# A change to a kernel

A Trainium2 kernel in raw Bass. Each change is traced through the code before it is run; then its result is given, and at the end why.

## The inputs

From the reference program:

~~~python
D_MODEL = 1024
BATCH = 1
SEQ = 256
DEPTH = 2
GRID_W = 64
CTX_LEN = 256
N_MIXERS = 4
ALPHA = (2 * DEPTH) ** 0.25
BETA = (8 * DEPTH) ** -0.25
LN_EPS = 1e-5
SHORT_CONV = 3
MOD_CHUNKS = 6
HY_ORDER = 2
HY_BANDS = 8
HY_EMB = 1 + 2 * HY_BANDS
HY_FILTER_W = 64
HY_TARGET = 1e-2
HY_FAST = 0.3
HY_SLOW = 1.5
RW_HEAD = 64
RW_HEADS = D_MODEL // RW_HEAD
RW_DECAY_LORA = 64
RW_AAA_LORA = 64
RW_GATE_LORA = 160
RW_GN_EPS = 64e-5
SSD_INNER = 2 * D_MODEL
SSD_HEAD = 64
SSD_HEADS = SSD_INNER // SSD_HEAD
SSD_STATE = 128
SSD_GROUPS = 4
SSD_CHUNK = 64
GDN_HEAD = 128
GDN_QK_HEADS = D_MODEL // GDN_HEAD
GDN_V_HEADS = 2 * GDN_QK_HEADS
GDN_CHUNK = 64
FFN_DENSE = 2816
N_EXPERTS = 8
TOP_K = 2
FFN_EXPERT = 3584
F32 = jnp.float32
kernel_name = 'hybrid_hyena_rwkv7_ssd_gdn_moe_trunk'
~~~

The reference program's inputs, by name, type and shape:

~~~text
x: float32 [1, 256, 1024]
c: float32 [1, 1024]
ctx: float32 [1, 256, 1024]
c_ctx: float32 [1024]
mod_w: float32 [2, 1024, 6144]
mod_b: float32 [2, 6144]
ln_g: float32 [2, 2, 1024]
ln_b: float32 [2, 2, 1024]
hy_w_in: float32 [1024, 3072]
hy_b_in: float32 [3072]
hy_conv_w: float32 [3, 3072]
hy_conv_b: float32 [3072]
hy_f_w1: float32 [17, 64]
hy_f_b1: float32 [64]
hy_f_w2: float32 [64, 64]
hy_f_b2: float32 [64]
hy_f_freq: float32 [2, 64]
hy_f_w3: float32 [64, 4096]
hy_decay: float32 [4, 1024]
hy_skip: float32 [2, 1024]
hy_w_out: float32 [1024, 1024]
hy_b_out: float32 [1024]
rw_mu: float32 [6, 1024]
rw_w_rkv: float32 [3, 1024, 1024]
rw_w0: float32 [2, 1024]
rw_w1: float32 [2, 1024, 64]
rw_w2: float32 [2, 64, 1024]
rw_a0: float32 [2, 1024]
rw_a1: float32 [2, 1024, 64]
rw_a2: float32 [2, 64, 1024]
rw_g1: float32 [1024, 160]
rw_g2: float32 [160, 1024]
rw_k_k: float32 [1024]
rw_k_a: float32 [1024]
rw_r_k: float32 [16, 64]
rw_lnx_g: float32 [1024]
rw_lnx_b: float32 [1024]
rw_w_out: float32 [1024, 1024]
ssd_w_in: float32 [1024, 5184]
ssd_conv_w: float32 [3, 3072]
ssd_conv_b: float32 [3072]
ssd_dt_bias: float32 [2, 32]
ssd_A_log: float32 [2, 32]
ssd_d_skip: float32 [32]
ssd_norm_g: float32 [2048]
ssd_w_out: float32 [2048, 1024]
gdn_w_in: float32 [1024, 6208]
gdn_conv_w: float32 [3, 4096]
gdn_dt_bias: float32 [2, 16]
gdn_A_log: float32 [2, 16]
gdn_norm_g: float32 [128]
gdn_w_out: float32 [2048, 1024]
ffn_w13: float32 [1, 1024, 5632]
ffn_w2: float32 [1, 2816, 1024]
moe_router: float32 [1, 1024, 8]
moe_w13: float32 [1, 8, 1024, 7168]
moe_w2: float32 [1, 8, 3584, 1024]
~~~

## The kernel

This version passes the check below. Parts that the changes do not touch are left out, as marked.

~~~python
from contextlib import ExitStack
import math
import numpy as np
import concourse.bass as bass
from concourse import mybir
F32 = mybir.dt.float32
F32R = mybir.dt.float32r
I32 = mybir.dt.int32
U32 = mybir.dt.uint32
ALU = mybir.AluOpType
ACT = mybir.ActivationFunctionType
AXX = mybir.AxisListType.X
P = 128
D = 1024
KT = D // P
SEQ = 256
T = 2 * SEQ
NB = T // P
# ... lines 19 to 23 left out
HY_W = 64
# ... lines 25 to 31 left out
N_EXP = 8
FE = 3584
EC = 4
EW = FE // EC
EH = EW // 2
EF = EW // P
LEVELS = (2, 4, 8, 16)
ARENA = 53000
# ... lines 40 to 44 left out
ROWS = {}
def _rows():
    for tile, names in enumerate([
        [("mod_b0", 48), ("mod_b1", 48)],
# ... lines 49 to 55 stand in the diff
            ROWS[name] = (tile, at, n)
# ... lines 57 to 63 stand in the diff
    ident = np.eye(P)
    mean = np.full((P, P), 1.0 / D)
    same_head = (i[:, None] // HN == i[None, :] // HN).astype(f64)
    common = np.concatenate([ident, mean, same_head, same_head / HN, np.ones((P, P)),
                             np.tile(np.arange(N_EXP), (P, 1)), i[:, None] < i[None, :], np.tile(i, (P, 1))], 1)
    L = SEQ
# ... lines 70 to 72 left out
    folded = np.concatenate([i, L - 1 - i])
    ang = ang[:, folded]
    fwd = np.concatenate([np.cos(ang), -np.sin(ang)], 1)
    fwd = fwd.reshape(2, P, 2 * L).transpose(1, 0, 2).reshape(P, -1)
# ... lines 77 to 82 left out
    negt = -t01.reshape(2, P).T
    notfirst = (i > 0).astype(f64)[:, None]
# ... lines 85 to 154 left out
    last = EC - 1
# ... lines 156 to 178 left out
        self.eng, self.sem, self.n = eng, sem, 0
# ... lines 180 to 183 left out
class Ring:
    def __init__(self, eng, loaded):
        self.eng, self.loaded, self.n, self.it16, self.free = eng, loaded, 0, 0, {}
    def slot_to_load(self, done):
        slot, self.n = self.n % RN, self.n + 1
        if slot in self.free:
            self.eng.wait_ge(*self.free[slot])
        self.free[slot] = done
        return slot
# ... lines 193 to 210 left out
    def read_loop(self, chunks, body, first=0):
# ... lines 212 to 226 left out
def build(nc, a, out, consts):
    ctx = ExitStack()
    with ctx, nc.allow_non_contiguous_dma(reason="a few short columns"):
        sems = {}
        def sem(name):
            if name not in sems:
                sems[name] = ctx.enter_context(nc.semaphore(name))
            return sems[name]
        arena = ctx.enter_context(nc.sbuf_tensor("arena", [P, ARENA], F32))
        bank = [ctx.enter_context(nc.psum_tensor(f"bank{i}", [P, 512], F32)) for i in range(8)]
        at = [0]
# ... lines 238 to 241 left out
        def mark(n=None):
            if n is not None:
                at[0] = n
            return at[0]
        def sb(*shape):
            n = int(np.prod(shape))
            v = arena[:, at[0]:at[0] + n]
            at[0] += n
            assert at[0] <= ARENA, at[0]
            if len(shape) == 2:
                v = v.rearrange("p (a b) -> p a b", b=shape[1])
            if len(shape) == 3:
                v = v.rearrange("p (a b c) -> p a b c", b=shape[1], c=shape[2])
            return v
        common = sb(7 * P + N_EXP)
        expert_no = common[:, 5 * P:5 * P + N_EXP]
        before, slot_no = common[:, 5 * P + N_EXP:6 * P + N_EXP], common[:, 6 * P + N_EXP:]
        ident, meanm, heads1, heads64, ones = (common[:, P * j:P * (j + 1)] for j in range(5))
        vec = sb(4 * P)
        modv = [sb(48, 2), sb(48, 2)]
# ... lines 262 to 267 left out
        XT = sb(KT, T)
        table = mark((mark() + 7) // 8 * 8)
        sb(3400)
        ut_at = mark((mark() + 7) // 8 * 8)
        UT = sb(KT, T)
# ... lines 273 to 275 left out
        mark(table)
        fwd, inv = sb(2, T), sb(4, P)
# ... lines 278 to 284 stand in the diff
        KSP = sb(8, D)
        tmp_at = mark()
        pad = [sb(2, SEQ + 2) for _ in range(2)]
        cv = [sb(T) for _ in range(2)]
        pr_at = mark()
# ... lines 290 to 306 stand in the diff
        sq_at = mark()
        SQ = sb(KT, T)
        sil = [sb(T), sb(T)]
        rt = [sb(T), sb(T)]
        std, rstd = sb(T), sb(T)
# ... lines 312 to 368 left out
        last = mark()
# ... lines 370 to 387 left out
        mod_g, mod_b = sb(KT), sb(KT)
# ... lines 389 to 422 left out
        def mv(layer, chunk, k, s):
            return modv[layer][:, chunk * KT + k, 1 - s:2 - s]
# ... lines 425 to 427 left out
            return v[:, k, 1 - s:2 - s]
        def ln_row(name, n):
# ... lines 430 to 436 stand in the diff
            return vec[:, bass.ds(tile * P + first + i, 1)]
        def b4(b):
            return bank[b][:, :].rearrange("p (b c) -> p b c", b=4)
        def each_block(m):
            return m.unsqueeze(2).to_broadcast([P, 2, NB, m.shape[-1]])
# ... lines 442 to 450 left out
        def settle(eng):
            eng.sem_inc(sem("settled"), 1)
# ... lines 453 to 465 left out
        def skip_to(eng, steps, name, item, done=None):
# ... lines 467 to 469 left out
            eng.sem_inc(sem(steps), names.index(name) - first)
        CHUNKS = [[0, 1, 2, 3, 4, 5, 6, 7], [3, 2, 1, 0, 7, 6, 5, 4]]
        block = ctx.enter_context(nc.Block())
        w_loaded = [sem(f"w_loaded{i}") for i in range(RN)]
        up_loaded = [sem(f"up_loaded{i}") for i in range(RN)]
        @block.sync
        def _(sp):
# ... lines 477 to 487 stand in the diff
                if len(src.shape) == 3:
                    flat = src.rearrange("a b c -> (a b c)")
                load("ld_rows", rows[first:first + n, tile, :], flat.rearrange("(r p) -> r p", p=P))
# ... lines 491 to 497 stand in the diff
                w = w.rearrange("(k p) n -> p k n", p=P)
# ... lines 499 to 510 stand in the diff
            def load13(f, s):
                dst = ring[s].rearrange("p (h k n) -> p h k n", h=2, n=P)
                sp.dma_start(dst[:, 0], w13[:, :, 0, bass.ds(f * P, P)]).then_inc(w_loaded[s], 16)
                sp.dma_start(dst[:, 1], w13[:, :, 1, bass.ds(f * P, P)]).then_inc(up_loaded[s], 16)
            ld.load_loop(FT, lambda f: (sem("hidden_full"), f + 1), load13)
            w2 = a["ffn_w2"][0].rearrange("(c p) n -> p c n", p=P)
            for c in range(FT // 2):
                s = ld.slot_to_load((sem("hidden_full"), FT + c + 1) if c < FT // 2 - 1 else (sem("out_full"), 16))
# ... lines 519 to 548 left out
            with sp.Fori(0, n_passes) as p:
                with sp.Fori(0, N_EXP) as e:
                    for q, (kind, c, half) in enumerate(LOADS):
# ... lines 552 to 555 left out
                        if kind == "down":
                            src = w2[:, bass.ds(e * (FE // P) + EF * c, EF), half * 512:half * 512 + 512]
                            dst = ering[s].rearrange("p (k n) -> p k n", n=512)
                        else:
                            first = (FE if kind == "up" else 0) + c * EW
                            src = w13[:, bass.ds(e * KT + 4 * half, 4), first:first + EW]
                            dst = ering[s].rearrange("p (k n) -> p k n", n=EW)
                        sp.dma_start(dst, src).then_inc(sem(f"ew_loaded{s}"), 16)
# ... lines 564 to 570 left out
        def _(pe):
            rg = Ring(pe, w_loaded)
# ... lines 573 to 652 stand in the diff
                for k in range(2):
                    pe.wait_ge(sem("ln_square"), 8 * (n - 1) + k + 1)
# ... lines 655 to 660 left out
            def turn_v(m):
                pe.wait_ge(sem("conv_done"), m + 1)
                if m >= 2:
                    pe.wait_ge(sem("v_taken"), m - 1)
# ... lines 665 to 667 left out
            for m in range(24):
# ... lines 669 to 673 left out
                for k in range(KT):
                    last = pe.matmul(bank[m % 4][:, :], w[:, k, :], UT[:, k, :], start=(k == 0), stop=(k == KT - 1))
                last.then_inc(sem("proj_full"), 1)
# ... lines 677 to 683 stand in the diff
                half, s = g // 2 % 2, g % 2
                if g >= 4:
# ... lines 686 to 1111 left out
            for tt in range(2):
# ... lines 1113 to 1115 left out
                if tt == 0:
                    last.then_inc(sem("tok_full"), 1)
                    pe.wait_ge(sem("logits_turned"), 1)
                    for t in range(2):
                        turned = pe.transpose(bank[5][:, t * N_EXP:(t + 1) * N_EXP], logit_t[0:N_EXP, t * P:(t + 1) * P],
# ... lines 1121 to 1158 left out
            def turn_hidden(c, item):
# ... lines 1160 to 1162 left out
                spare = bank[7][:, 3 * P:4 * P]
# ... lines 1164 to 1226 left out
        def _(act):
            def load(name, dst, src):
                act.dma_start(dst, src).then_inc(sem(name), 16)
            load("ld_sine", hw1[0:HY_EMB, :], a["hy_f_w1"])
            load("ld_sine", arena[:, feats_at:table0_end], consts[1][:, feats_at - table:])
# ... lines 1232 to 1277 stand in the diff
                for j in range(4):
                    act.wait_ge(sem("ln_centred"), 8 * (n - 1) + 2 * j + 2)
                    act.activation(SQ[:, 2 * j:2 * j + 2, :], XT[:, 2 * j:2 * j + 2, :], ACT.Square)\
                        .then_inc(sem("ln_square"), 2)
            def ln_root(n, width=T):
# ... lines 1283 to 1286 left out
                act.activation(rstd[:, 0:width], std[:, 0:width], ACT.Exp, scale=-0.5).then_inc(sem("ln_rstd"), 1)
            for m in range(24):
                act.wait_ge(sem("proj_full"), m + 1)
                if m >= 2:
                    act.wait_ge(sem("conv_done"), m - 1)
                act.activation(pad[m % 2][:, :, 1:SEQ + 1], bank[m % 4][:, :].rearrange("p (s t) -> p s t", s=2),
                               ACT.Identity, bias=col("hy_b_in", m)).then_inc(sem("proj_taken"), 1)
                if 1 <= m <= KT:
                    act.wait_ge(sem("v_turned"), m)
                    act.copy(ZT[:, :, (m - 1) * P:m * P], bank[4 + (m - 1) % 2][:, :].rearrange("p (t c) -> p t c", t=NB))\
# ... lines 1297 to 1302 stand in the diff
                    act.wait_ge(sem("z_turned"), 2 * g + tt + 1)
                    act.copy(ZT[:, 2 * s + tt, half * 512:half * 512 + 512], bank[6 + tt][:, :]).then_inc(sem("z_taken"), 1)
            rw = Ring(act, w_loaded)
            rw.n = ffn_start
            def upper(f):
# ... lines 1308 to 1311 left out
                act.copy(WH[s % 2], ring[s].rearrange("p (c n) -> p c n", n=P)).then_inc(sem("ffn_high"), 1)
# ... lines 1313 to 1318 left out
            for j in range(4):
                act.wait_ge(sem("ln_scaled"), 2 * j + 2)
                for k in (2 * j, 2 * j + 1):
                    for s in range(2):
                        act.activation(UH[k // 4][:, k % 4, seg[s]], XT[:, k, seg[s]], ACT.Identity,
                                       bias=per_stream(fold_shift[0], k, s), scale=per_stream(fold_scale[0], k, s))
                for k in (2 * j, 2 * j + 1):
                    last = act.activation(UT[:, k, seg[0]], XT[:, k, seg[0]], ACT.Identity,
                                          bias=per_stream(fold_shift[0], k, 0), scale=per_stream(fold_scale[0], k, 0))
                last.then_inc(sem("u_high"), 1)
            def silu(f, j):
                act.wait_ge(sem("hidden_full"), f + 1)
                act.wait_ge(sem("sil_free"), f + 1)
                act.activation(sil[j % 2], bank[2 * ((ffn_start + j) % 2)][:, :], ACT.Silu).then_inc(sem("sil_ready"), 1)
            rw.read_loop(FT - 1, lambda f: silu(f, upper(f + 1) - 1 - ffn_start))
            silu(FT - 1, FT - 1)
            for c in range(FT // 2):
                s = rw.loaded_slot()
                act.wait_ge(sem("hidden_full"), FT + c - 1)
                act.copy(WH[s % 2], ring[s].rearrange("p (c n) -> p c n", n=P)).then_inc(sem("ffn_high"), 1)
                act.wait_ge(sem("hidden_mult"), 2 * c + 2)
                act.copy(HH[c % 2], H[:, 2 * c:2 * c + 2, :]).then_inc(sem("ffn_high"), 1)
# ... lines 1341 to 1343 left out
            def kept(dst, j, k, s=None):
                scale = mu_rest[:, j * KT + k:j * KT + k + 1]
# ... lines 1346 to 1350 left out
            for j in range(4):
                act.wait_ge(sem("ln_scaled"), 8 + 2 * j + 2)
                for k in (2 * j, 2 * j + 1):
                    for s in range(2):
                        last = act.activation(UP[:, k, s, 1:SEQ + 1], XT[:, k, seg[s]], ACT.Identity,
                                              bias=per_stream(fold_shift[1], k, s), scale=per_stream(fold_scale[1], k, s))
# ... lines 1357 to 1509 left out
            for k in range(KT):
                act.wait_ge(sem("ln_scaled"), 16 + k + 1)
                act.activation(UT[:, k, seg[1]], XT[:, k, seg[1]], ACT.Identity, bias=mod_b[:, k:k + 1],
                               scale=mod_g[:, k:k + 1]).then_inc(sem("u_ready"), 1)
# ... lines 1514 to 1519 left out
            act.activation(w12[:, :, 1:2], w12[:, :, 0:1], ACT.Exp).then_inc(sem("gap_exp"), 1)
            for tt in range(2):
                act.wait_ge(sem("tok_full"), 3 + tt)
                for h in range(2):
                    act.copy(XTOK[:, tt, h * 512:h * 512 + 512], bank[6 * tt + h][:, :]).then_inc(sem("tok_taken"), 1)
# ... lines 1525 to 1549 left out
            act.sem_inc(sem("expert_copies"), len(STEPS["expert_copies"]))
# ... lines 1551 to 1578 left out
            for tt in range(2):
# ... lines 1580 to 1582 left out
                act.wait_ge(sem("fin_square"), tt + 1)
                act.activation(stat[:, tt, 2:3], stat[:, tt, 1:2], ACT.Sqrt, bias=eps[:, 0:1], scale=1.0 / D)\
# ... lines 1585 to 1600 stand in the diff
                for s in range(2):
                    pool.tensor_scalar(XT[:, k, seg[s]], XT[:, k, seg[s]], float(ALPHA), per_stream(gate_bias, k, s),
                                       ALU.mult, ALU.add).then_inc(sem("x_scaled1"), 1)
            for g in range(8):
                for f in range(2):
                    p0, p1, p2, p3 = (pr, pr1)[f]
                    pool.wait_ge(sem("bins_mult"), 4 * g + 2 * f + 1)
                    pool.tensor_tensor(p0, p0, p1, ALU.subtract).then_inc(sem("pool_re"), 1)
# ... lines 1609 to 1613 left out
                pool.tensor_tensor(Y[:, g % 2, 1, :], pr[2], pr1[2], ALU.subtract).then_inc(sem("pool_sums"), 1)
                pool.tensor_tensor(Y[:, g % 2, 3, :], pr[2], pr1[2], ALU.add).then_inc(sem("pool_sums"), 1)
# ... lines 1616 to 1664 left out
            pool.sem_inc(sem("pair_finish"), len(STEPS["pair_finish"]))
            pool.sem_inc(sem("pair_pool"), len(STEPS["pair_pool"]) - 2)
            pool.sem_inc(sem("ahead_pool"), len(STEPS["ahead_pool"]))
# ... lines 1668 to 1688 left out
        def _(dve):
            link = Chain(dve, sem("dve_chain"))
            link(dve.memset(eps[:, 0:1], LN_EPS))
# ... lines 1692 to 1698 stand in the diff
                dve.wait_ge(sem("sine_in"), j + 1)
# ... lines 1700 to 1706 stand in the diff
                link(dve.scalar_tensor_tensor(out=arg, in0=t, scalar=-6.28125, in1=arg, op0=ALU.mult, op1=ALU.add))
# ... lines 1708 to 1754 stand in the diff
                        last = dve.tensor_scalar(UT[:, k, seg[s]], XT[:, k, seg[s]], mv(layer, first + 1, k, s),
                                                 mv(layer, first, k, s), ALU.mult, ALU.add)
                    if k % (KT // 2) == KT // 2 - 1:
                        last.then_inc(sem("u_ready"), 1)
            def fold(n, layer, first):
                scale = modv[layer][:, (first + 1) * KT:(first + 2) * KT, :]
                shift = modv[layer][:, first * KT:(first + 1) * KT, :]
                g = ln_row("ln_g", n).unsqueeze(2).to_broadcast([P, KT, 2])
                b = ln_row("ln_b", n).unsqueeze(2).to_broadcast([P, KT, 2])
                dve.tensor_tensor(fold_scale[n - 1], scale, g, ALU.mult)
                dve.tensor_scalar(kept_scale[n - 1], ln_row("ln_g", n), float(ALPHA), None, ALU.mult)
                dve.tensor_scalar(kept_shift[n - 1], ln_row("ln_b", n), float(ALPHA), None, ALU.mult)
                link(dve.tensor_tensor(fold_shift[n - 1], scale, b, ALU.mult))
                link(dve.tensor_tensor(fold_shift[n - 1], fold_shift[n - 1], shift, ALU.add))
# ... lines 1769 to 1787 left out
                        .then_inc(sem("square_pair"), 1)
                dve.wait_ge(sem("ln_centred"), 8 * n)
# ... lines 1790 to 1802 stand in the diff
            dve.tensor_scalar(mu_rest, mu, -1.0, 1.0, ALU.mult, ALU.add)
            for p_ in pad:
                link(dve.memset(p_[:, :, 0:1], 0.0))
                link(dve.memset(p_[:, :, SEQ + 1:SEQ + 2], 0.0))
            for m in range(24):
# ... lines 1808 to 1815 left out
                link(dve.scalar_tensor_tensor(out=dst, in0=pd[:, :, 0:SEQ], scalar=col("hy_conv_w", m), in1=dst,
                                              op0=ALU.mult, op1=ALU.add))
# ... lines 1818 to 1824 stand in the diff
                for f in range(2):
                    p0, p1, p2, p3 = (pr, pr1)[f]
                    re, im = bank[f][:, :], bank[2 + f][:, :]
                    kr, ki = KSP[:, 4 * n + f, cs], KSP[:, 4 * n + 2 + f, cs]
# ... lines 1829 to 1833 left out
                    dve.sem_inc(sem("bins_mult"), 1)
# ... lines 1835 to 1838 left out
                    dve.sem_inc(sem("bins_mult"), 1)
                    dve.sem_inc(sem("bins_taken"), 1)
            def real_sums(g):
# ... lines 1842 to 1844 left out
                dve.tensor_tensor(Y[:, g % 2, 0, :], pr[0], pr1[0], ALU.add).then_inc(sem("dve_sums"), 1)
                dve.tensor_tensor(Y[:, g % 2, 2, :], pr[0], pr1[0], ALU.subtract).then_inc(sem("dve_sums"), 1)
# ... lines 1847 to 1861 left out
            def lower(f, j):
                s = (ffn_start + j) % RN
                dve.wait_ge(sem("ffn_high"), f + 1)
                dve.tensor_tensor(WL[s], ring[s].rearrange("p (c n) -> p c n", n=P), WH[s % 2].bitcast(F32),
                                  ALU.subtract).then_inc(sem("ffn_low"), 1)
            lower(0, 0)
# ... lines 1868 to 1873 stand in the diff
                for k in (2 * j, 2 * j + 1):
                    last = dve.tensor_scalar(UT[:, k, seg[1]], XT[:, k, seg[1]], per_stream(fold_scale[0], k, 1),
                                             per_stream(fold_shift[0], k, 1), ALU.mult, ALU.add)
                last.then_inc(sem("u_whole"), 1)
            def u_low(j):
# ... lines 1879 to 1881 left out
                dve.tensor_tensor(UL[g][:, c:c + 2, :], UT[:, 2 * j:2 * j + 2, :], UH[g][:, c:c + 2, :].bitcast(F32),
                                  ALU.subtract).then_inc(sem("u_low"), 1)
# ... lines 1884 to 1896 left out
            def hid(f, j):
# ... lines 1898 to 1901 left out
                dve.sem_inc(sem("hidden_taken"), 1)
                dve.sem_inc(sem("sil_free"), 1)
            with_loop(dve, FT - 1, lambda f, j: (lower(f + 1, j + 1), hid(f, j)))
            hid(FT - 1, FT - 1)
            for c in range(FT // 2):
                s = (ffn_start + FT + c) % RN
                dve.wait_ge(sem("ffn_high"), FT + 2 * c + 1)
                dve.tensor_tensor(WL[s], ring[s].rearrange("p (c n) -> p c n", n=P), WH[s % 2].bitcast(F32),
                                  ALU.subtract).then_inc(sem("ffn_low"), 1)
# ... lines 1911 to 2010 left out
                dve.scalar_tensor_tensor(out=YN, in0=YN, scalar=dcol("rw_lnx_b", i), in1=BON, op0=ALU.add, op1=ALU.add)\
# ... lines 2012 to 2291 left out
def kernel(**inputs):
# ... lines 2293 to 2300 left out
    consts = []
    for n, v in enumerate(constants()):
        arrays[f"const_{n}_dram"] = v
        consts.append(nc.dram_tensor(f"const_{n}_dram", v.shape, mybir.dt.from_np(v.dtype), kind="ExternalInput").ap())
# ... lines 2305 to 2308 left out
~~~

## The check

Each version is built for the chip and then run in the instruction-level simulator with its race detector on. The run must end, and the outputs must be finite and agree with the reference within bounds. A version can fail by a data race, a semaphore race, a deadlock, NaN or inf, wrong values, a read of memory that it has not written, or a refusal by the build. The simulator fills memory that was never written with NaN and refuses most reads of bytes that still belong to an earlier tile.

## Change 1, to the kernel above

~~~diff
--- before.py
+++ after.py
@@ -49,7 +49,7 @@
         [("ln_g", 32), ("ln_b", 32), ("hy_b_in", 24), ("hy_conv_b", 24)],
         [("hy_conv_w", 72), ("hy_b_out", 8), ("rw_mu", 48)],
         [("rw_w0", 16), ("rw_a0", 16), ("rw_k_k", 8), ("rw_k_a", 8), ("rw_r_k", 8), ("rw_lnx_g", 8),
-         ("rw_lnx_b", 8), ("c", 8), ("c_ctx", 8)],
+         ("rw_lnx_b", 8)],
     ]):
         at = 0
         for name, n in names:
@@ -57,7 +57,9 @@
             at += n
     return ROWS
 _rows()
-ROW_FILL = [96, 112, 128, 88]
+ROW_FILL = [96, 112, 128, 72]
+EARLY = 3 * 4
+LATE_AT = 9
 def constants():
     f64 = np.float64
     i = np.arange(P)
@@ -278,7 +280,7 @@
         feats_at = mark()
         feats, negt, notfirst = sb(SEQ), sb(2), sb(1)
         table0_end = mark()
-        hw1, hw2, hcol = sb(HY_W), sb(HY_W), sb(4)
+        hw1, hw2, hcol, c_cols = sb(HY_W), sb(HY_W), sb(4), sb(2, KT)
         mark(work)
         X1, X2 = sb(KT, T), sb(KT, T)
         ZT = sb(NB, D)
@@ -290,17 +292,21 @@
         pr = [sb(T) for _ in range(4)]
         silu_c = sb(KT, 32)
         gate_t = sb(T)
+        cv_spare_at = mark()
         cv_spare = sb(T)
         pr1 = [*cv, gate_t, cv_spare]
-        dec = KSP[:, 4:8, :].rearrange("p a b -> p (a b)")
+        dec = KSP[:, 4:8, :].rearrange("p o (h c) -> p o h c", c=512)
         rows = KSP[:, 0:1, 0:512].rearrange("p a (r c) -> p (a r) c", c=P)
         xin = X2.rearrange("p a b -> p (a b)").rearrange("p (a b) -> p a b", b=D)
         skip = X1.rearrange("p a b -> p (a b)")[:, 0:2 * D]
         hargs = [X1[:, 4 + j, 0:SEQ] for j in range(4)]
         w3 = ZT.rearrange("p a b -> p (a b)")
-        kcs = UT.rearrange("p a b -> p (a b)").rearrange("p (s t d) -> p s t d", s=2, t=2)
+        kcs = X2.rearrange("p a b -> p (a b)").rearrange("p (s t d) -> p s t d", s=2, t=2)
         Y = UT.rearrange("p a b -> p (a b)").rearrange("p (s f d) -> p s f d", s=2, f=4)
         mod_rows = [arena[:, v:v + 6 * 256].rearrange("p (c n) -> p c n", n=256) for v in (tmp_at, pr_at)]
+        rows_late = arena[:, cv_spare_at - T:cv_spare_at + T].rearrange("p (c n) -> p c n", n=256)
+        spare = tmp_at + 3 * 256
+        win_f = [[gate_t, cv_spare], [arena[:, spare + T * j:spare + T * (j + 1)] for j in range(2)]]
         work8 = mark((work + 7) // 8 * 8)
         Hf = sb(FT * T)
         H = Hf.rearrange("p (f t) -> p f t", t=T)
@@ -430,7 +436,10 @@
             tile, first, _ = ROWS[name]
             return vec[:, tile * P + first + (n - 1) * KT:tile * P + first + n * KT]
         ffn_start = 24 + 12 + 24 + 4
-        win_f = [gate_t, cv_spare]
+        def mod_row(layer, ch):
+            return rows_late[:, ch - 3, :] if layer == 0 and ch >= 3 else mod_rows[layer][:, ch, :]
+        def mod_count(layer, c):
+            return ("late_full", c - EARLY + 1) if layer == 0 and c >= EARLY else ("mod_full", EARLY * layer + c + 1)
         seg = [slice(0, SEQ), slice(SEQ, T)]
         def dcol(name, i):
             tile, first, n = ROWS[name]
@@ -477,11 +486,14 @@
             ld = Ring(sp, w_loaded)
             def load(name, dst, src, n=16):
                 sp.dma_start(dst, src).then_inc(sem(name), 16)
+            for j, src in enumerate((a["c"][0], a["c_ctx"])):
+                load("ld_c", c_cols[:, j, :], src.rearrange("(k p) -> p k", p=P))
             load("ld_common", common, consts[0])
+            load("ld_x", xin[:, 0:2, :], a["ctx"][0].rearrange("(t p) d -> p t d", p=P))
+            load("ld_x", xin[:, 2:4, :], a["x"][0].rearrange("(t p) d -> p t d", p=P))
             for name in ROWS:
                 tile, first, n = ROWS[name]
-                src = {"mod_b0": a["mod_b"][0:1], "mod_b1": a["mod_b"][1:2], "c_ctx": a["c_ctx"],
-                       "c": a["c"]}.get(name, a.get(name))
+                src = {"mod_b0": a["mod_b"][0:1], "mod_b1": a["mod_b"][1:2]}.get(name, a.get(name))
                 flat = src
                 if len(src.shape) == 2:
                     flat = src.rearrange("a b -> (a b)")
@@ -491,7 +503,8 @@
             def load_mod(layer, c):
                 w = a["mod_w"][layer].rearrange("(k p) n -> p k n", p=P)
                 ch, kp = divmod(c, 4)
-                s = ld.slot_to_load((sem("mod_full"), c + 1 + 24 * layer))
+                name, count = mod_count(layer, c)
+                s = ld.slot_to_load((sem(name), count))
                 sp.dma_start(ring[s].rearrange("p (k n) -> p k n", n=D), w[:, 2 * kp:2 * kp + 2, ch * D:(ch + 1) * D])\
                     .then_inc(w_loaded[s], 16)
             def load_cols(w, c, name):
@@ -499,12 +512,14 @@
                 s = ld.slot_to_load((sem(name), 2 * c + 2))
                 sp.dma_start(ring[s].rearrange("p (k n) -> p k n", n=256), w[:, :, c * 256:(c + 1) * 256])\
                     .then_inc(w_loaded[s], 16)
-            for c in range(24):
+            for c in range(EARLY):
                 load_mod(0, c)
-            for c in range(12):
-                load_cols(a["hy_w_in"], c, "proj_full")
-                load_mod(1, 2 * c)
-                load_mod(1, 2 * c + 1)
+            for m in range(24):
+                if m % 2 == 0:
+                    load_cols(a["hy_w_in"], m // 2, "proj_full")
+                load_mod(1, m)
+                if LATE_AT <= m < LATE_AT + EARLY:
+                    load_mod(0, EARLY + m - LATE_AT)
             for c in range(4):
                 load_cols(a["hy_w_out"], c, "out_full")
             w13 = a["ffn_w13"][0].rearrange("(k p) (h n) -> p k h n", p=P, h=2)
@@ -573,80 +588,98 @@
             pe.wait_ge(sem("ld_sine"), 16 * 7)
             pe.matmul(bank[5][0:HY_W, 0:SEQ], hw1[0:HY_EMB, :], feats[0:HY_EMB, :], start=True, stop=True)\
                 .then_inc(sem("sine_in"), 1)
-            pe.wait_ge(sem("ld_common"), 16)
-            pe.wait_ge(sem("ld_rows"), 16 * len(ROWS))
-            for j, n in enumerate(ROW_FILL):
-                last = pe.transpose(bank[0][:, j * P:j * P + n], rows[0:n, j, :], ident[0:n, 0:n])
-            last.then_inc(sem("rows_turned"), 1)
             pe.wait_ge(sem("sine_out"), 1)
-            pe.matmul(bank[6][0:HY_W, 0:SEQ], hw2[0:HY_W, :], hargs[2][0:HY_W, :], start=True, stop=True)\
+            pe.matmul(bank[4][0:HY_W, 0:SEQ], hw2[0:HY_W, :], hargs[2][0:HY_W, :], start=True, stop=True)\
                 .then_inc(sem("sine_in"), 1)
             def mod_chunk(layer, c):
                 ch, kp = divmod(c, 4)
+                late = layer == 0 and ch >= 3
+                n = 3 * layer + ch
+                b = 4 + ch % 2 if late else 6 + n % 2
                 s = rg.loaded_slot()
-                if kp == 0 and 6 * layer + ch >= 2:
-                    pe.wait_ge(sem("mod_taken"), 6 * layer + ch - 1)
+                if kp == 0 and late and ch == 5:
+                    pe.wait_ge(sem("late_taken"), 1)
+                if kp == 0 and not late and n >= 2:
+                    pe.wait_ge(sem("mod_taken"), n - 1)
                 w = ring[s].rearrange("p (k n) -> p k n", n=D)
                 for k in range(2):
                     for g in range(4):
-                        last = pe.matmul(bank[6 + ch % 2][32 * g:32 * g + 32, 0:256], silu_c[:, 2 * kp + k, :],
+                        last = pe.matmul(bank[b][32 * g:32 * g + 32, 0:256], silu_c[:, 2 * kp + k, :],
                                          w[:, k, g * 256:(g + 1) * 256], start=(kp == 0 and k == 0),
                                          stop=(kp == 3 and k == 1))
-                last.then_inc(sem("mod_full"), 1)
-            def mod_turn(layer):
-                pe.wait_ge(sem("mod_taken"), 6 * (layer + 1))
+                last.then_inc(sem(mod_count(layer, c)[0]), 1)
+            def mod_turn(layer, first, last, b):
                 picked = ident.rearrange("p (g r) -> p g r", r=32)[:, :, 0:2]
-                for j in range(12):
-                    last = pe.matmul(bank[6][:, 8 * j:8 * j + 8], mod_rows[layer][:, j // 2, (j % 2) * P:(j % 2 + 1) * P],
-                                     picked, start=True, stop=True)
-                last.then_inc(sem("mod_turned"), 1)
-            pe.wait_ge(sem("vec_ready"), 1)
-            pe.wait_ge(sem("ld_filter"), 16 * 3)
-            pe.wait_ge(sem("sine_out"), 2)
-            pe.wait_ge(sem("silu_ready"), 2)
-            for n in range(2):
-                for half in range(2):
-                    h = 2 * n + half
-                    if h:
-                        pe.wait_ge(sem("window"), 4 * h)
-                    if h == 2:
-                        pe.wait_ge(sem("x_taken"), 8)
+                for ch in range(first, last):
+                    for h in range(2):
+                        turned = pe.matmul(bank[b][:, 16 * ch + 8 * h:16 * ch + 8 * h + 8], mod_row(layer, ch)[:, h * P:(h + 1) * P],
+                                           picked, start=True, stop=True)
+                turned.then_inc(sem("mod_turned"), 1)
+            def filters(u):
+                n, half = divmod(u, 2)
+                for tt in range(2):
+                    if u >= 1:
+                        pe.wait_ge(sem("filter_taken"), 2 * (u - 1) + tt + 1)
                     for j in range(2):
                         cs = slice((2 * n + j) * D + half * 512, (2 * n + j) * D + half * 512 + 512)
-                        last = pe.matmul(bank[4 + j][:, :], ones[0:1, :], dec[0:1, cs], start=True, stop=True)
+                        last = pe.matmul(bank[2 * tt + j][:, :], hargs[3][0:HY_W, tt * P:(tt + 1) * P], w3[0:HY_W, cs],
+                                         start=True, stop=True)
                     last.then_inc(sem("filter_full"), 1)
+            def spectra(u):
+                half = u % 2
+                pe.wait_ge(sem("pool_taps"), 2 * u + 2)
+                pe.wait_ge(sem("taps_ready"), 2 * u + 2)
+                for o in range(4):
+                    c, f = divmod(o, 2)
+                    if 4 * u + o >= 2:
+                        pe.wait_ge(sem("spectrum_taken"), 4 * u + o - 1)
                     for tt in range(2):
-                        if h:
-                            pe.wait_ge(sem("filter_taken"), 2 * h + tt - 1)
-                        if h == 2:
-                            pe.wait_ge(sem("spectrum_taken"), 8)
-                        for j in range(2):
-                            cs = slice((2 * n + j) * D + half * 512, (2 * n + j) * D + half * 512 + 512)
-                            last = pe.matmul(bank[2 * tt + j][:, :], hargs[3][0:HY_W, tt * P:(tt + 1) * P], w3[0:HY_W, cs],
-                                             start=True, stop=True)
-                        last.then_inc(sem("filter_full"), 1)
-                        for c in range(3):
-                            mod_chunk(0, 6 * h + 3 * tt + c)
-                pe.wait_ge(sem("ld_x"), 48)
-                pe.wait_ge(sem("pool_taps"), 4 * (n + 1))
-                pe.wait_ge(sem("taps_ready"), 4 * (n + 1))
-                for o in range(8):
-                    c, f, half = o // 4, o // 2 % 2, o % 2
-                    if o >= 4:
-                        pe.wait_ge(sem("spectrum_taken"), 8 * n + o - 3)
-                    for tt in range(2):
-                        last = pe.matmul(bank[o % 4][:, :], fwd[:, tt, c * SEQ + f * P:c * SEQ + (f + 1) * P],
+                        last = pe.matmul(bank[4 + o % 2][:, :], fwd[:, tt, c * SEQ + f * P:c * SEQ + (f + 1) * P],
                                          kcs[:, c, tt, half * 512:half * 512 + 512], start=(tt == 0), stop=(tt == 1))
                     last.then_inc(sem("spectrum_full"), 1)
-                if n == 0:
-                    pe.wait_ge(sem("window"), 8)
-                    for k in range(KT):
-                        if k >= 2:
-                            pe.wait_ge(sem("x_taken"), k - 1)
-                        for t in range(NB):
-                            last = pe.transpose(bank[4 + k % 2][:, t * P:(t + 1) * P], xin[:, t, k * P:(k + 1) * P], ident)
-                        last.then_inc(sem("x_turned"), 1)
-            mod_turn(0)
+            pe.wait_ge(sem("ld_common"), 16)
+            pe.wait_ge(sem("ld_x"), 32)
+            def turn_x(first, last_k):
+                for k in range(first, last_k):
+                    if k >= 2:
+                        pe.wait_ge(sem("x_taken"), k - 1)
+                    for t in range(NB):
+                        last = pe.transpose(bank[6 + k % 2][:, t * P:(t + 1) * P], xin[:, t, k * P:(k + 1) * P], ident)
+                    last.then_inc(sem("x_turned"), 1)
+            turn_x(0, 4)
+            pe.wait_ge(sem("sine_out"), 2)
+            pe.wait_ge(sem("ld_filter"), 16 * 2)
+            filters(0)
+            turn_x(4, KT)
+            pe.wait_ge(sem("ld_rows"), 16 * len(ROWS))
+            for j, n in enumerate(ROW_FILL):
+                last = pe.transpose(bank[5][:, j * P:j * P + n], rows[0:n, j, :], ident[0:n, 0:n])
+            last.then_inc(sem("rows_turned"), 1)
+            pe.wait_ge(sem("silu_ready"), 1)
+            pe.wait_ge(sem("x_taken"), KT)
+            mod_chunk(0, 0)
+            mod_chunk(0, 1)
+            filters(1)
+            mod_chunk(0, 2)
+            pe.wait_ge(sem("ld_table0"), 16)
+            pe.wait_ge(sem("vec_ready"), 1)
+            spectra(0)
+            mod_chunk(0, 3)
+            mod_chunk(0, 4)
+            filters(2)
+            mod_chunk(0, 5)
+            mod_chunk(0, 6)
+            spectra(1)
+            mod_chunk(0, 7)
+            mod_chunk(0, 8)
+            filters(3)
+            mod_chunk(0, 9)
+            spectra(2)
+            mod_chunk(0, 10)
+            mod_chunk(0, 11)
+            pe.wait_ge(sem("mod_taken"), 3)
+            mod_turn(0, 0, 3, 7)
+            spectra(3)
             pe.wait_ge(sem("spectrum_taken"), 16)
             def ln_var(n):
                 b = bank[ln_banks(n)[1]][:, :]
@@ -677,7 +710,14 @@
                 if 1 <= m <= KT:
                     turn_v(m - 1)
                 mod_chunk(1, m)
-            mod_turn(1)
+                if LATE_AT <= m < LATE_AT + EARLY:
+                    if m == LATE_AT:
+                        pe.wait_ge(sem("v_taken"), KT)
+                    mod_chunk(0, EARLY + m - LATE_AT)
+            pe.wait_ge(sem("late_taken"), 3)
+            mod_turn(0, 3, 6, 4)
+            pe.wait_ge(sem("mod_taken"), 9)
+            mod_turn(1, 0, 6, 6)
             pe.wait_ge(sem("v_taken"), 8)
             pe.wait_ge(sem("proj_taken"), 24)
             def forward(g):
@@ -1232,46 +1272,73 @@
             load("ld_sine", hw2[0:HY_W, :], a["hy_f_w2"])
             for j, s in enumerate([a["hy_f_b1"], a["hy_f_b2"], a["hy_f_freq"][0], a["hy_f_freq"][1]]):
                 load("ld_sine", hcol[0:HY_W, j:j + 1], s.rearrange("(p o) -> p o", o=1))
-            load("ld_filter", dec[0:1, :], a["hy_decay"].rearrange("a (o b) -> o (a b)", o=1))
+            decay = a["hy_decay"].rearrange("a (o b) -> o (a b)", o=1)
+            def load_decay(n):
+                act.dma_start(dec[:, 2 * n:2 * n + 2].rearrange("p o h c -> p (o h c)"),
+                              decay[:, 2 * n * D:(2 * n + 2) * D].partition_broadcast(P)).then_inc(sem("ld_decay"), 16)
+            load_decay(0)
             load("ld_filter", skip[0:1, :], a["hy_skip"].rearrange("a (o b) -> o (a b)", o=1))
             load("ld_filter", w3[0:HY_W, :], a["hy_f_w3"])
-            load("ld_x", arena[:, table:feats_at], consts[1][:, 0:feats_at - table])
-            load("ld_x", xin[:, 0:2, :], a["ctx"][0].rearrange("(t p) d -> p t d", p=P))
-            load("ld_x", xin[:, 2:4, :], a["x"][0].rearrange("(t p) d -> p t d", p=P))
+            load("ld_table0", arena[:, table:feats_at], consts[1][:, 0:feats_at - table])
+            load_decay(1)
             link = Chain(act, sem("act_chain"))
-            pe_x = sem("x_turned")
-            for j in range(2):
+            act.wait_ge(sem("silu_clear"), 1)
+            act.wait_ge(sem("ld_c"), 32)
+            link(act.activation(silu_c[:, :, 0], c_cols[:, 0, :], ACT.Silu))
+            act.activation(silu_c[:, :, 1], c_cols[:, 1, :], ACT.Silu).then_inc(sem("silu_ready"), 1)
+            def sine(j):
                 act.wait_ge(sem("sine_arg"), j + 1)
                 act.activation(hargs[2 + j][0:HY_W, :], hargs[1][0:HY_W, :], ACT.Sin).then_inc(sem("sine_out"), 1)
-            act.wait_ge(sem("ld_filter"), 16 * 3)
-            act.activation(dec[0:1, :], dec[0:1, :], ACT.Abs).then_inc(sem("silu_ready"), 1)
-            act.wait_ge(sem("vec_ready"), 1)
-            link(act.activation(silu_c[:, :, 0], vec[:, 3 * P + 72:3 * P + 80], ACT.Silu))
-            act.activation(silu_c[:, :, 1], vec[:, 3 * P + 80:3 * P + 88], ACT.Silu).then_inc(sem("silu_ready"), 1)
+            def copy_x(first, last):
+                for k in range(first, last):
+                    act.wait_ge(sem("x_turned"), k + 1)
+                    act.copy(XT[:, k, :], bank[6 + k % 2][:, :]).then_inc(sem("x_taken"), 1)
+            def rates(u):
+                n, half = divmod(u, 2)
+                d = dec[:, 2 * n:2 * n + 2, half, :]
+                act.wait_ge(sem("ld_decay"), 16 * (n + 1))
+                act.activation(d, d, ACT.Abs).then_inc(sem("decay_rate"), 1)
+            def windows(u):
+                n, half = divmod(u, 2)
+                act.wait_ge(sem("decay_rate"), u + 1)
+                for tt in range(2):
+                    if u >= 1:
+                        act.wait_ge(sem("filter_taken"), 2 * (u - 1) + tt + 1)
+                    for j in range(2):
+                        act.activation(win_f[tt][j], dec[:, 2 * n + j, half, :], ACT.Exp, scale=negt[:, tt:tt + 1])\
+                            .then_inc(sem("window"), 1)
+            def copy_spectra(u):
+                n, half = divmod(u, 2)
+                for o in range(4):
+                    act.wait_ge(sem("spectrum_full"), 4 * u + o + 1)
+                    act.copy(KSP[:, 4 * n + o, half * 512:half * 512 + 512], bank[4 + o % 2][:, :])\
+                        .then_inc(sem("spectrum_taken"), 1)
             def take_mod(layer, ch):
-                act.wait_ge(sem("mod_full"), 24 * layer + 4 * ch + 4)
-                act.copy(mod_rows[layer][:, ch, :], bank[6 + ch % 2][:, 0:256]).then_inc(sem("mod_taken"), 1)
-            for n in range(2):
-                for q in range(4):
-                    g = 4 * n + q
-                    half, tt = q // 2, q % 2
-                    act.wait_ge(sem("filter_full"), 6 * n + 3 * half + 1)
-                    if g >= 1:
-                        act.wait_ge(sem("filter_taken"), g)
-                    for j in range(2):
-                        act.activation(win_f[j], bank[4 + j][:, :], ACT.Exp, scale=negt[:, tt:tt + 1])\
-                            .then_inc(sem("window"), 1)
-                    if g in (1, 2, 3, 5, 6, 7):
-                        take_mod(0, g - 1 if g < 4 else g - 2)
-                for o in range(8):
-                    act.wait_ge(sem("spectrum_full"), 8 * n + o + 1)
-                    c, f, half = o // 4, o // 2 % 2, o % 2
-                    act.copy(KSP[:, 4 * n + 2 * c + f, half * 512:half * 512 + 512], bank[o % 4][:, :])\
-                        .then_inc(sem("spectrum_taken"), 1)
-                if n == 0:
-                    for k in range(KT):
-                        act.wait_ge(pe_x, k + 1)
-                        act.copy(XT[:, k, :], bank[4 + k % 2][:, :]).then_inc(sem("x_taken"), 1)
+                late = layer == 0 and ch >= 3
+                n = 3 * layer + ch
+                name, count = mod_count(layer, 4 * ch + 3)
+                act.wait_ge(sem(name), count)
+                act.copy(mod_row(layer, ch), bank[4 + ch % 2 if late else 6 + n % 2][:, 0:256])\
+                    .then_inc(sem("late_taken" if late else "mod_taken"), 1)
+            sine(0)
+            rates(0)
+            copy_x(0, 3)
+            sine(1)
+            windows(0)
+            copy_x(3, KT)
+            rates(1)
+            windows(1)
+            copy_spectra(0)
+            take_mod(0, 0)
+            rates(2)
+            windows(2)
+            copy_spectra(1)
+            take_mod(0, 1)
+            rates(3)
+            windows(3)
+            copy_spectra(2)
+            take_mod(0, 2)
+            copy_spectra(3)
             def ready_log():
                 act.activation(eps[:, 4:5], eps[:, 0:1], ACT.Ln)
             def ln_squares(n):
@@ -1297,6 +1364,8 @@
                         .then_inc(sem("v_taken"), 1)
                 if m % 4 == 3:
                     take_mod(1, m // 4)
+                if m in (LATE_AT + 4, LATE_AT + 8, LATE_AT + 12):
+                    take_mod(0, 2 + (m - LATE_AT) // 4)
             for g in range(4):
                 half, s = g // 2, g % 2
                 for tt in range(2):
@@ -1585,16 +1654,16 @@
                     .then_inc(sem("fin_std"), 1)
         @block.gpsimd
         def _(pool):
-            for n in range(2):
-                for q in range(4):
-                    g = 4 * n + q
-                    half, tt = q // 2, q % 2
-                    pool.wait_ge(sem("taps"), g + 1)
-                    if q == 0 and n == 1:
-                        pool.wait_ge(sem("spectrum_full"), 8)
-                    cs = slice(half * 512, half * 512 + 512)
-                    pool.tensor_tensor(kcs[:, 0, tt, cs], pr[0], pr[1], ALU.add).then_inc(sem("pool_taps"), 1)
-                    pool.tensor_tensor(kcs[:, 1, tt, cs], pr[0], pr[1], ALU.subtract).then_inc(sem("taps_ready"), 1)
+            pool.wait_ge(sem("x_turned"), KT)
+            for u in range(4):
+                cs = slice(u % 2 * 512, u % 2 * 512 + 512)
+                if u >= 2:
+                    pool.wait_ge(sem("spectrum_full"), 4 * (u - 1))
+                for tt in range(2):
+                    pool.wait_ge(sem("taps"), 2 * u + tt + 1)
+                    pool.tensor_tensor(kcs[:, 0, tt, cs], pr[2 * tt], pr[2 * tt + 1], ALU.add).then_inc(sem("pool_taps"), 1)
+                    pool.tensor_tensor(kcs[:, 1, tt, cs], pr[2 * tt], pr[2 * tt + 1], ALU.subtract)\
+                        .then_inc(sem("taps_ready"), 1)
             pool.wait_ge(sem("u_ready"), 2)
             pool.wait_ge(sem("folded"), 1)
             for k in range(KT):
@@ -1692,7 +1761,7 @@
             link(dve.memset(eps[:, 1:2], RW_GN_EPS))
             link(dve.memset(eps[:, 2:3], 1e-6))
             link(dve.memset(eps[:, 3:4], 0.0))
-            link(dve.memset(silu_c, 0.0))
+            dve.memset(silu_c, 0.0).then_inc(sem("silu_clear"), 1)
             dve.wait_ge(sem("ld_sine"), 16 * 7)
             magic = float(1.5 * 2 ** 23)
             for j in range(2):
@@ -1700,7 +1769,7 @@
                 arg, t = hargs[0][0:HY_W, :], hargs[1][0:HY_W, :]
                 if j == 1:
                     dve.wait_ge(sem("sine_out"), 1)
-                link(dve.tensor_scalar(arg, bank[5 + j][0:HY_W, 0:SEQ], hcol[0:HY_W, j:j + 1],
+                link(dve.tensor_scalar(arg, bank[5 - j][0:HY_W, 0:SEQ], hcol[0:HY_W, j:j + 1],
                                        hcol[0:HY_W, 2 + j:3 + j], ALU.add, ALU.mult))
                 link(dve.tensor_scalar(t, arg, 1.0 / (2 * math.pi), magic, ALU.mult, ALU.add))
                 link(dve.tensor_scalar(t, t, magic, None, ALU.subtract))
@@ -1708,47 +1777,50 @@
                 link(dve.scalar_tensor_tensor(out=arg, in0=t, scalar=-(2 * math.pi - 6.28125), in1=arg,
                                               op0=ALU.mult, op1=ALU.add))
                 dve.tensor_scalar(t, arg, -3.1415925, 3.1415925, ALU.max, ALU.min).then_inc(sem("sine_arg"), 1)
-                if j == 0:
-                    dve.wait_ge(sem("rows_turned"), 1)
-                    for i, n in enumerate(ROW_FILL):
-                        last = dve.tensor_copy(vec[:, i * P:i * P + n], bank[0][:, i * P:i * P + n])
-                    last.then_inc(sem("vec_ready"), 1)
-            dve.wait_ge(sem("ld_filter"), 16 * 3)
-            for n in range(2):
-                for q in range(4):
-                    g = 4 * n + q
-                    half, tt = q // 2, q % 2
-                    b = 2 * tt
+            def taps(u):
+                n, half = divmod(u, 2)
+                for tt in range(2):
+                    g = 2 * u + tt
+                    fwd_taps, bwd_taps = pr[2 * tt], pr[2 * tt + 1]
                     dve.wait_ge(sem("window"), 2 * g + 2)
-                    dve.wait_ge(sem("filter_full"), 6 * n + 3 * half + tt + 2)
-                    if g >= 1:
-                        dve.wait_ge(sem("taps_ready"), g)
-                        dve.wait_ge(sem("pool_taps"), g)
-                    link(dve.tensor_tensor(pr[0], bank[b][:, :], win_f[0], ALU.mult))
+                    dve.wait_ge(sem("filter_full"), g + 1)
+                    if u >= 1:
+                        dve.wait_ge(sem("taps_ready"), g - 1)
+                        dve.wait_ge(sem("pool_taps"), g - 1)
+                    link(dve.tensor_tensor(fwd_taps, bank[2 * tt][:, :], win_f[tt][0], ALU.mult))
                     if tt == 0:
-                        link(dve.tensor_tensor(pr[0][0:1, :], pr[0][0:1, :],
+                        link(dve.tensor_tensor(fwd_taps[0:1, :], fwd_taps[0:1, :],
                                                skip[0:1, n * D + half * 512:n * D + half * 512 + 512], ALU.add))
-                        link(dve.scalar_tensor_tensor(out=pr[1], in0=bank[b + 1][:, :], scalar=notfirst,
-                                                      in1=win_f[1], op0=ALU.mult, op1=ALU.mult))
+                        link(dve.scalar_tensor_tensor(out=bwd_taps, in0=bank[1][:, :], scalar=notfirst,
+                                                      in1=win_f[0][1], op0=ALU.mult, op1=ALU.mult))
                     else:
-                        link(dve.tensor_tensor(pr[1], bank[b + 1][:, :], win_f[1], ALU.mult))
+                        link(dve.tensor_tensor(bwd_taps, bank[3][:, :], win_f[1][1], ALU.mult))
                     dve.sem_inc(sem("taps"), 1)
                     dve.sem_inc(sem("filter_taken"), 1)
-            def modulation(layer):
-                dve.wait_ge(sem("mod_turned"), layer + 1)
-                name = f"mod_b{layer}"
-                tile, first, n = ROWS[name]
-                bias = vec[:, tile * P + first:tile * P + first + n]
-                ps = bank[6][:, 0:96].rearrange("p (c h g s) -> p c g h s", c=6, h=2, g=4)
-                for ch in range(6):
+            dve.wait_ge(sem("ld_filter"), 16 * 2)
+            taps(0)
+            dve.wait_ge(sem("rows_turned"), 1)
+            for i, n in enumerate(ROW_FILL):
+                last = dve.tensor_copy(vec[:, i * P:i * P + n], bank[5][:, i * P:i * P + n])
+            last.then_inc(sem("vec_ready"), 1)
+            taps(1)
+            taps(2)
+            taps(3)
+            def modulation(layer, first, last, b):
+                tile, at, n = ROWS[f"mod_b{layer}"]
+                bias = vec[:, tile * P + at:tile * P + at + n]
+                ps = bank[b][:, 0:96].rearrange("p (c h g s) -> p c g h s", c=6, h=2, g=4)
+                for ch in range(first, last):
                     for s in range(2):
                         link(dve.tensor_tensor(modv[layer][:, ch * KT:(ch + 1) * KT, s].rearrange("p (g h) -> p g h", h=2),
                                                ps[:, ch, :, :, s],
                                                bias[:, ch * KT:(ch + 1) * KT].rearrange("p (g h) -> p g h", h=2), ALU.add))
-                for ch in (1, 4):
-                    v = modv[layer][:, ch * KT:(ch + 1) * KT, :]
-                    link(dve.tensor_scalar(v, v, 1.0, None, ALU.add))
-            modulation(0)
+                    if ch % 3 == 1:
+                        v = modv[layer][:, ch * KT:(ch + 1) * KT, :]
+                        link(dve.tensor_scalar(v, v, 1.0, None, ALU.add))
+            dve.wait_ge(sem("mod_turned"), 1)
+            dve.wait_ge(sem("vec_ready"), 1)
+            modulation(0, 0, 3, 7)
             def modulate(layer, first, streams=(0, 1)):
                 for k in range(KT):
                     for s in streams:
@@ -1790,13 +1862,12 @@
             def scale_pair(j):
                 x = XT[:, 2 * j:2 * j + 2, :]
                 dve.tensor_tensor(x, x, rstd.unsqueeze(1).to_broadcast([P, 2, T]), ALU.mult).then_inc(sem("ln_scaled"), 2)
-            dve.wait_ge(sem("spectrum_full"), 16)
+            dve.wait_ge(sem("x_taken"), KT)
             modulate(0, 0)
             tile, first, n = ROWS["hy_b_out"]
             out_bias = vec[:, tile * P + first:tile * P + first + n]
             dve.tensor_tensor(gate_bias, modv[0][:, 2 * KT:3 * KT, :], out_bias.unsqueeze(2).to_broadcast([P, KT, 2]),
                               ALU.mult).then_inc(sem("folded"), 1)
-            fold(1, 0, 3)
             tile, first, n = ROWS["rw_mu"]
             mu = vec[:, tile * P + first:tile * P + first + n]
             dve.tensor_scalar(mu_half, mu, 0.5, None, ALU.mult)
@@ -1818,7 +1889,10 @@
                 dve.scalar_tensor_tensor(out=dst, in0=pd[:, :, 2:SEQ + 2], scalar=col("hy_conv_w", 48 + m), in1=dst,
                                          op0=ALU.mult, op1=ALU.add).then_inc(sem("conv_done"), 1)
             dve.wait_ge(sem("conv_done"), 24)
-            modulation(1)
+            dve.wait_ge(sem("mod_turned"), 2)
+            modulation(0, 3, 6, 4)
+            dve.wait_ge(sem("mod_turned"), 3)
+            modulation(1, 0, 6, 6)
             def products(g):
                 n, half = g // 4, g // 2 % 2
                 cs = slice(half * 512, half * 512 + 512)
@@ -1868,6 +1942,8 @@
             dve.sem_inc(sem("hidden_taken"), 2)
             dve.sem_inc(sem("sil_free"), 2)
             centre(1)
+            fold(1, 0, 3)
+            dve.sem_inc(sem("folded"), 1)
             fold(2, 1, 0)
             def turn_on(j):
                 dve.wait_ge(sem("ln_scaled"), 2 * j + 2)
~~~

### Trace

1. Hunks in order.
- `ROWS` drops "c" and "c_ctx", and `ROW_FILL[3]` becomes 72. `EARLY` and `LATE_AT` are new.
- `c_cols` is allocated behind `hcol`. `dec` becomes a `p o h c` view of KSP rows 4..7, now filled on all 128 partitions. `kcs` moves from UT to X2. `rows_late`, `mod_row` and `mod_count` are new, and `win_f` gets a second pair.
- SP: `ld_c`, `ld_x` and a new ring order (12 early mod chunks; 12 late ones from m=9).
- PE: banks 0-3 filters, 4/5 spectra, 6/7 x turns and mod, `mod_turn` split in three.
- ACT: `load_decay` twice on `ld_decay`, `ld_table0`, then sines, rates, windows, spectra copies, late `take_mod`.
- Pool: taps from four `pr` tiles.
- DVE: `silu_clear`, `bank[5 - j]`, `taps(u)`, split `modulation`, `fold(1, 0, 3)` moved, one more `folded`.

2. Rows. Without the two c entries, tile 3 holds 16+16+8·5 = 72, equal to `ROW_FILL[3]`. `ld_rows` still waits for `16 * len(ROWS)`, every load. `c_cols` is 16 words after 64+64+4. With the visible 1024+512+256+3 words, the table region reaches about 1.9K of the 3400 reserved. `ld_c` gets two DMAs and is awaited at 32, the whole total.

3. Are `kcs` and `xin`, both in X2, kept apart? `pool.wait_ge(sem("x_turned"), KT)` precedes the first write to `kcs`, and `x_turned` 8 rides on the last transpose. Pool's u=2 overwrites half 0 after `spectrum_full` 4, the end of `spectra(0)`; u=3 waits for 8. Both reuses are held. UT is thereby free for `modulate(0, 0)`, so dropping the `spectrum_full` 16 wait loses nothing there; XT is covered by `x_taken` KT.

4. `dec` against spectra. Rates and windows for n=1 use KSP rows 6 and 7. `copy_spectra(2)` writes rows 4..7, half 0. It comes after `windows(3)` on ACT, and half 0 was last read by `windows(2)`; half 1 is overwritten only by `copy_spectra(3)`. ACT's wait on `spectrum_full` orders these overwrites: the spectra follow Pool's sums, these follow DVE's taps, and the taps waited for `window`. `rows` in KSP row 0 is read by transposes ahead of `spectra(0)`, and PE matmuls complete in program order, so `spectrum_full` 1 covers them.

5. Windows and taps. `win_f[1]` spans tmp_at+768..1792; early mod rows end at tmp_at+768. `windows(1)`, tt=0 waits `filter_taken` 1, and DVE's `taps(0)` releases it. For g=2 DVE waits `taps_ready` and `pool_taps` ≥ 1, freeing `pr[0:2]`; for g=7 it waits ≥ 6, freeing `pr[2:4]` from g=5. PE's `filters(u)` waits 2(u-1)+tt+1 for banks 2tt and 2tt+1. No conflict here.

6. Banks. Bank 5 goes from sine 0 (released by `sine_out` 1) to rows (released by `vec_ready`) to spectra. Bank 4 is released by `sine_out` 2. Mod n=0 in bank 6 follows `x_taken` 8; n=2 waits `mod_taken` 1. `mod_turn(0, 0, 3, 7)` follows `mod_taken` 3. Could `mod_chunk(1, 0)`, n=3, bank 7, overrun DVE's `modulation(0, 0, 3, 7)`? Its own wait is only `mod_taken` ≥ 2, but the projection ahead of it needs UT, which DVE writes after that modulation. The wait on `u_ready` stands in left-out lines, so this rests on the data dependence. Late ch=3 (bank 5) starts at m=9 after `v_taken` 8, ch=5 reuses bank 5 after `late_taken` 1, and `mod_turn(0, 3, 6, 4)` follows `late_taken` 3.

7. Deadlock. PE turns k=0..3 needing `x_taken` up to 2; ACT's `copy_x(0, 3)` gives 3. k=4 needs 3, k=5 needs 4, given by `copy_x(3, KT)` after `windows(0)`, which needs nothing further from PE. `mod_chunk(0, 8)` needs `take_mod(0, 0)`, which needs `mod_full` 4, issued by chunk 3. PE's `mod_taken` 3 needs `mod_full` 12, already issued. At m=17 PE needs `late_taken` 1, given by ACT at m=13 with `late_full` 4 from PE's m=12. Ring order matches on SP and PE, and 12+12+24+12+4 = 64 equals `ffn_start`. No cycle appears.

8. DMA semaphores on ACT. `ld_sine` is awaited at 16·7, `ld_filter` at 32 of 32, `ld_x` at 32 of 32, `ld_table0` at 16 of 16. `ld_decay` differs. `load_decay(0)` and `load_decay(1)` each add 16, and both are issued before any wait in the ACT stream. Then `rates(0)` runs `act.wait_ge(sem("ld_decay"), 16 * (n + 1))` with n=0, that is 16 of a total of 32.

9. Is the second transfer ordered behind that wait? Between `load_decay(0)` and `load_decay(1)` stand only three `dma_start` calls. The waits on `silu_clear`, `ld_c` and `sine_arg` come after both. So when the wait for 16 is evaluated, both DMAs can be in flight. The Trainium skill's DMA page states that completion is not FIFO per issuing engine, and that a wait for 16·(k+1) can pass early when two in-flight DMAs share one semaphore, because the later one's engine completions fill the count. Sharing the ACT queue is therefore no order. The value 16 can be made of increments from either transfer.

10. Consequence: `act.activation(d, d, ACT.Abs)` on KSP rows 4 and 5 may read or overwrite words still being written by `load_decay(0)`. The same flaw is thus also a possible data race, but the wait itself is the primary defect. `rates(2)` and `rates(3)` wait for 32, the whole total, and are sound.

11. Remaining places. `decay[:, ...].partition_broadcast(P)` is taken on a [1, 2048] slice; whether the result keeps the unit dimension against a [P, 2048] destination cannot be read from the printed lines and is a build risk. The `folded` increments have one printed wait, at 1, met by `gate_bias`; any other wait would have to stand in left-out lines. `rows_late` covers `gate_t` and `cv_spare` from m=13; left-out uses of `gate_t` in the projection loop cannot be checked. `fold(1, 0, 3)` follows the late modulation and precedes the scaling of LN 1.

12. Weighing. Banks, rings, tap reuse and queue order hold in the printed lines. The `ld_decay` wait at 16, with 32 in flight from two unordered DMAs, is a wait that different increments can meet, independent of input values. The forecast is that a semaphore race is reported there first; the broadcast shape is a smaller build risk, and a pass remains possible only if same-queue DMAs are taken as ordered.

Verdict before the run: it fails with a semaphore race (chance of passing: 17 in 100).

### Result

The version failed with a semaphore race.

~~~text
SemaphoreRace: Activation (I-10946) waits for semaphore $202 ld_decay >= 16, which can be met by Activation (I-10933) (incremented it to 16) and also by Activation (I-10937) (incremented it to 32): on hardware the wait may pass after either.
~~~

## Trying a fix

Steps 8 and 9 found it: I-10946 is the `ld_decay` wait for 16 in `rates(0)`, I-10933 is `load_decay(0)` and I-10937 is `load_decay(1)`. The second load must follow that wait; moving it needs no further semaphore and leaves rates 2 and 3 waiting for 32.

~~~diff
--- before.py
+++ after.py
@@ -1281,5 +1281,4 @@
             load("ld_filter", w3[0:HY_W, :], a["hy_f_w3"])
             load("ld_table0", arena[:, table:feats_at], consts[1][:, 0:feats_at - table])
-            load_decay(1)
             link = Chain(act, sem("act_chain"))
             act.wait_ge(sem("silu_clear"), 1)
@@ -1323,4 +1322,5 @@
             sine(0)
             rates(0)
+            load_decay(1)
             copy_x(0, 3)
             sine(1)
~~~

Only the first load can now meet the wait in `rates(0)`. The wait for 16 in `rates(1)` follows the second load's issue, but that load's increments are ordered after the counted 16, so it is safe too. Totals stay at 32, no semaphore is added, and no wait gains a cycle. The remaining risk is a second fault in left-out lines, chiefly a wait on `folded` or a use of `gate_t`. Chance of passing: 77 in 100.

The patched version passed the check.

The pass confirms the order of issue for the checker; the patched version was not run on a chip. The patch cures the fault, with more order than a separate semaphore would need. It gives up the overlap of the two decay loads: the second is now issued only after the waits on `silu_clear`, `ld_c`, `sine_arg` 1 and `ld_decay` 16, though its rows are first read in `rates(2)`. No other printed place needs mending.

## Why change 1 failed

The deciding rule is from the Trainium skill's DMA page: two DMAs in flight that share one semaphore can fill each other's count, so 16 of 32 names neither transfer. A chip could be harmed: `ACT.Abs` could work on stale words (not run). The earlier kernel loaded `dec` with one DMA on `ld_filter` and waited for `16 * 3`, the total of its three loads.

The trace in hindsight. The forecast was right, and steps 8 and 9 decided it. Step 8 also lists `ld_x` under ACT, though the change moves its two loads to the SP block; nothing rests on that. The possible data race of step 10 has the same root, and the patched version lacks it because the wait for 16 can be met only by the first load. Its pass settles for the checker the doubts of step 11 about `partition_broadcast`, `gate_t` and possible other waits on `folded`, since it keeps all three as they were. Step 6 rested in part on left-out `u_ready` waits.

To carry over. When several DMAs share one semaphore, for instance after a load is split, check every wait below the total: unless the earlier transfer is awaited before the next is issued, the count does not say which transfer landed, even on one queue.
